# A change to a kernel

A Trainium2 kernel in Tile. Each change is traced through the code before it is run; then its result is given, and at the end why.

## The inputs

From the reference program:

~~~python
D_MODEL = 1024
BATCH = 1
SEQ = 1024
DEPTH = 1
RET_HEADS = 4
RET_DK = 256
RET_DV = 512
RET_CHUNK = 128
RET_QK_W = RET_HEADS * RET_DK
RET_V_W = RET_HEADS * RET_DV
ATT_GROUPS = ((128, 1), (512, 4), (2048, 16))
N_ATT_GROUPS = len(ATT_GROUPS)
ATT_HEADS_PER_GROUP = 4
ATT_HEAD_DIM = 128
ATT_GROUP_W = ATT_HEADS_PER_GROUP * ATT_HEAD_DIM
N_ATT_HEADS = N_ATT_GROUPS * ATT_HEADS_PER_GROUP
REL_BUCKETS = 32
REL_MAX_DIST = 2048
D_FF = 4 * D_MODEL
N_BRANCHES = 2
RMS_EPS = 1e-6
GN_EPS = 1e-5
ROPE_BASE = 10000.0
IN_SIZES = ([RET_QK_W, RET_QK_W, RET_V_W, RET_V_W]
            + [ATT_GROUP_W] * (3 * N_ATT_GROUPS)
            + [D_MODEL] * N_BRANCHES)
IN_COLS = sum(IN_SIZES)
IN_OFFSETS = [sum(IN_SIZES[:i + 1]) for i in range(len(IN_SIZES) - 1)]
kernel_name = "hybrid_retention_dilated_attn_block"
_drawn_inputs = setup_inputs
def setup_inputs(seed: int = 0) -> dict:
    key = jax.random.key(seed)
    ks = jax.random.split(key, 18)
    nrm = jax.random.normal
    f32 = jnp.float32
    return {
        "x": nrm(ks[0], (BATCH, SEQ, D_MODEL), f32),
        "c": nrm(ks[1], (BATCH, D_MODEL), f32),
        "w_ada": nrm(ks[2], (DEPTH, D_MODEL, 6 * D_MODEL), f32) * D_MODEL ** -0.5,
        "b_ada": nrm(ks[3], (DEPTH, 6 * D_MODEL), f32) * 0.02,
        "norm1_g": 1.0 + 0.02 * nrm(ks[4], (DEPTH, D_MODEL), f32),
        "w_in": nrm(ks[5], (DEPTH, D_MODEL, IN_COLS), f32) * D_MODEL ** -0.5,
        "rel_bias": nrm(ks[6], (REL_BUCKETS, N_ATT_HEADS), f32) * 0.5,
        "ret_gn_g": 1.0 + 0.02 * nrm(ks[7], (DEPTH, RET_V_W), f32),
        "ret_gn_b": 0.02 * nrm(ks[8], (DEPTH, RET_V_W), f32),
        "w_ret_out": nrm(ks[9], (DEPTH, RET_V_W, D_MODEL), f32) * RET_V_W ** -0.5,
        "w_att_out": nrm(ks[10], (DEPTH, ATT_GROUP_W, D_MODEL), f32) * ATT_GROUP_W ** -0.5,
        "w_o": nrm(ks[11], (DEPTH, D_MODEL, D_MODEL), f32) * D_MODEL ** -0.5,
        "norm2_g": 1.0 + 0.02 * nrm(ks[12], (DEPTH, D_MODEL), f32),
        "w_ff1": nrm(ks[13], (DEPTH, D_MODEL, D_FF), f32) * D_MODEL ** -0.5,
        "w_ff2": nrm(ks[14], (DEPTH, D_FF, D_MODEL), f32) * D_FF ** -0.5,
        "norm_f_g": 1.0 + 0.02 * nrm(ks[15], (D_MODEL,), f32),
    }
def setup_inputs(seed=0):
    import zlib
    import numpy as np
    out = dict(_drawn_inputs(seed))
    spreads = {}
    factors = {'norm1_g': 5.291,
     'ret_gn_g': 21.418,
     'ret_gn_b': 21.525,
     'norm2_g': 13.749,
     'norm_f_g': 21.063,
     'rel_bias': 14.762}
    for name, (base, spread) in spreads.items():
        noise = np.random.default_rng([zlib.crc32(name.encode()), seed]).standard_normal(out[name].shape)
        drawn = base * np.exp(spread * noise) if base else spread * noise
        out[name] = __import__('jax').numpy.asarray(drawn.astype(out[name].dtype))
    for name, factor in factors.items():
        out[name] = (out[name] * factor).astype(out[name].dtype)
    return out
~~~

## The kernel

This version passes the check below. Parts that the changes do not touch are left out, as marked.

~~~python
import itertools
import math
from contextlib import ExitStack
import numpy as np
import concourse.bass as bass
import concourse.tile as tile
from concourse import mybir
from concourse._compat import with_exitstack
F32 = mybir.dt.float32
F32R = mybir.dt.float32r
AF = mybir.ActivationFunctionType
ALU = mybir.AluOpType
AX = mybir.AxisListType
P = 128
D = 1024
S = 1024
NK = D // P
# ... lines 18 to 28 left out
GATES = tuple(i for i in range(16) if not any(i in c for c in COVER))
# ... lines 30 to 35 left out
CS_MH = 141
# ... lines 37 to 44 left out
class Steps:
# ... lines 46 to 50 left out
        self.marks.append(sum(len(loads) for loads, _, _ in self.steps))
    def add(self, body, loads=(), manual=False):
        self.steps.append((list(loads), body, manual))
# ... lines 54 to 107 left out
def block_kernel(ctx, tc, io, stop=None, dbg=None):
    nc = tc.nc
    ctx.enter_context(tc.manual_schedule())
    def fv(t):
        return t.bitcast(F32)
    dram = ctx.enter_context(tc.tile_pool(name="dram", bufs=1, space=bass.MemoryType.DRAM))
    cst = ctx.enter_context(tc.tile_pool(name="cst", bufs=1))
    wraw = ctx.enter_context(tc.tile_pool(name="wraw", bufs=3))
    whl = ctx.enter_context(tc.tile_pool(name="whl", bufs=3))
# ... lines 117 to 136 left out
    pad = cst.tile([P, 2 * NK], F32, name="ng2")
# ... lines 138 to 142 left out
    mhalf = ct[:, CS_MH:CS_MH + 8]
# ... lines 144 to 147 left out
        lo = whl.tile([P, 1024], F32R, tag="wl", name=raw.name + "l")
# ... lines 149 to 152 left out
    def mm3(outs, w, xs, first, last, skip=False):
# ... lines 154 to 165 left out
    class Blocks:
# ... lines 167 to 171 left out
        def prep(self, *items):
            for q, n in items:
                b11, b12 = self.raw[q, 1][:, :512], self.raw[q, 1][:, 512:]
                b21, b22 = self.raw[q, 2][:, :512], self.raw[q, 2][:, 512:]
# ... lines 176 to 191 left out
        def flush(self):
            if self.low:
                _, _, t, src = self.low
# ... lines 195 to 226 left out
        def run(self, items, sums, before=lambda q, n: None, after=lambda q, n: None, ahead=()):
            for q, n in items:
# ... lines 229 to 232 left out
                while sums and len(self.slots) > 1:
                    self.prep(sums.pop(0))
                self.flush()
                if n not in ahead:
# ... lines 237 to 252 left out
    def x4(name, dt=F32):
        return xpool.tile([P, 1024], dt, tag="x", bufs=26, name=name)
    xt = [x4(f"xt{k}") for k in range(NK)]
    rb1 = x4("rb1")
    onehot = [x4("onehot0"), x4("onehot1")]
    rows = [x4("rows"), onehot[1][:, 384:]]
    brow_d = [dram.tile([12, 384], F32, name=f"browd{g}") for g in range(3)]
    bias_d = [[dram.tile([P, 384], F32, name=f"biasd{g}_{a}") for a in range(4)] for g in range(3)]
    early = {}
    def early_load(k):
        for i in (SC1 + k, SH1 + k):
            early[i] = x4(f"em{i}")
            nc.sync.dma_start(early[i], io["w_ada"][i])
        nc.sync.dma_start(xt[k], io["xT"][k])
# ... lines 267 to 274 left out
    def rstd_of(ss, name, pool):
        nb = ss.shape[1]
        rs = pool.tile([P, 8], F32, tag="rs", bufs=2, name=name + "rs")
        nc.vector.tensor_scalar(rs[:, :nb], ss, 1.0 / D, RMS_EPS, op0=ALU.mult, op1=ALU.add)
        nc.gpsimd.tensor_tensor(rs[:, :nb], rs[:, :nb], mhalf[:, :nb], op=ALU.pow)
# ... lines 280 to 290 left out
    first = {"lows": []}
    def bias_cut(t, g):
        return t[0][:, 384 * g:384 * g + 384] if g < 2 else t[1][:, :384]
    def startup(issue, prepare, limits):
        limits = iter(limits)
        first["release"] = lambda: issue(next(limits))
        crow, orow = x4("crow")[:1], x4("orow")[:1, :P]
        nc.vector.memset(rel[32:33], 1.0)
        nc.vector.memset(orow, 1.0)
        nc.sync.dma_start(crow, io["c"])
        xn = [x4(f"xn{b}") for b in range(NC)]
        for b in range(NC):
            nc.sync.dma_start(xn[b], io["x"][b])
            if b == 1:
                nc.sync.dma_start(rel[:32], io["rel_bias"])
                for g in range(3):
                    nc.sync.dma_start(bias_cut(onehot, g)[:33], io["onehot"][:, 384 * g:384 * g + 384])
            if b == 4:
                nc.sync.dma_start(ct, io["cst"])
                nc.sync.dma_start(vec, io["vec"])
# ... lines 311 to 326 left out
        first["rb"] = [rstd_bcast(rs, 4 * j, 4, f"n1{j}") for j in range(2)]
# ... lines 328 to 332 left out
        first["lows"].pop(0)()
# ... lines 334 to 344 left out
    def mod1(k, parts=(SC1, SH1)):
        for i in parts:
            i += k
            t = early[i]
            nc.vector.scalar_tensor_tensor(t, t, 1.0, cb, op0=ALU.mult, op1=ALU.mult, accum_out=mods[:, i:i + 1])
    def mod_prep(i):
        def prep(raw):
            nc.vector.scalar_tensor_tensor(raw, raw, 1.0, cb, op0=ALU.mult, op1=ALU.mult,
# ... lines 353 to 355 left out
    def mod_load(i):
        return io["w_ada"][i], mod_prep(i)
    def h1_mods(k):
        sh = mods[:, SH1 + k:SH1 + k + 1]
        nc.vector.tensor_add(sh, sh, vec[:, VC_BADA + SH1 + k:VC_BADA + SH1 + k + 1])
        nc.vector.scalar_tensor_tensor(a1[:, k:k + 1], mods[:, SC1 + k:SC1 + k + 1], bs1[:, k:k + 1],
                                       vec[:, VC_N1 + k:VC_N1 + k + 1], op0=ALU.add, op1=ALU.mult)
    def h1_scale(k, j=None):
        ts = slice(0, S) if j is None else slice(512 * j, 512 * j + 512)
        t = xt[k][:, ts]
        nc.vector.scalar_tensor_tensor(t, t, a1[:, k:k + 1], rb1 if j is None else first["rb"][j],
                                       op0=ALU.mult, op1=ALU.mult)
        nc.scalar.activation(hh[k][:, ts], t, AF.Identity, bias=mods[:, SH1 + k:SH1 + k + 1])
    def h1_low(k):
        nc.vector.scalar_tensor_tensor(hl[k], xt[k], mods[:, SH1 + k:SH1 + k + 1], fv(hh[k]),
                                       op0=ALU.add, op1=ALU.subtract)
# ... lines 372 to 379 left out
    def at(gen, n, call):
        for i, _ in enumerate(gen):
# ... lines 382 to 384 left out
    def drain(gen):
        for _ in gen:
            pass
    def weave(main, n, fill, m, lag=0, rest=True):
        done = 0
        for i, _ in enumerate(main):
# ... lines 391 to 395 left out
    ret_ctx = ExitStack()
    R = {}
    def open_ret():
        x_ctx.close()
        R["p"] = ret_ctx.enter_context(tc.tile_pool(name="ret", bufs=1, reuse_waits="tile"))
        R["state"] = R["p"].tile([P, 2, DV], F32, name="state")
        R["sh"] = R["p"].tile([P, 2, DV], F32R, name="stateh")
        R["sl"] = R["p"].tile([P, 2, DV], F32R, name="statel")
    def etile(name, dt=F32):
        return R["p"].tile([P, 1024], dt, tag="E", bufs=12, name=name)
    y_d = dram.tile([P, 4, 8, 512], F32, name="y")
# ... lines 407 to 414 stand in the diff
        nc.gpsimd.dma_start(flat(out), flat(y), accum_op=ALU.add, max_dma_last_dim=8192)
    def weight_sums(t):
        for i, v in enumerate((VC_GNG, VC_GNB)):
# ... lines 418 to 431 stand in the diff
        dma_sum(yt_d["t3"], b12, b22)
        dma_sum(yt_d["t2"], yt_d["t1"], b22)
        dma_sum(yt_d["t4"], yt_d["t2"], b21)
    hd = {}
    NG = H * NC
    qk_d = [dram.tile([P, 4, S], F32, name=f"qkd{h}") for h in range(H)]
    v_d = [dram.tile([P, NC, 2, DV], F32, name=f"vd{h}") for h in range(H)]
    def fetch(i):
        h, c = divmod(i, NC)
        if i > 1:
            hd["qk", i] = R["p"].tile([P, 4, C], F32, tag="qk", bufs=4, name=f"qk{h}{c}")
        elif i == 0:
            t = whl.tile([P, 1024], F32, tag="wl", name="qk01").rearrange("p (a b c) -> p a b c", a=2, b=4)
            for j in range(2):
                hd["qk", j] = t[:, j]
                nc.sync.dma_start(t[:, j], qk_d[0][:, :, j * C:(j + 1) * C])
        if i > 1:
            nc.sync.dma_start(hd["qk", i], qk_d[h][:, :, c * C:(c + 1) * C])
        if i > 0:
            v = R["p"].tile([P, 2, DV], F32R, tag="V", bufs=4, name=f"v{h}{c}")
        else:
            v = whl.tile([P, 1024], F32R, tag="wh", name="v00").rearrange("p (a b) -> p a b", a=2)
        hd["v", i] = v
        nc.sync.dma_start(fv(v), v_d[h][:, c])
    def flat(ps):
        return ps.rearrange("p a b -> p (a b)")
    def jit_qk(i):
        src = hd["qk", i]
        if i > 1:
            t = R["p"].tile([P, 2, 4, C], F32R, tag="j", bufs=2, name=f"j{i}")
        else:
            t = whl.tile([P, 1024], F32R, tag=("wh", "wl")[i], name=f"j{i}")
            t = t.rearrange("p (a b c) -> p a b c", a=2, b=4)
        nc.scalar.copy(t[:, 0], src)
        nc.gpsimd.tensor_sub(t[:, 1], src, fv(t[:, 0]))
        hd["j", i] = t
    def s_kt(i):
# ... lines 469 to 491 left out
        if pk is not None:
# ... lines 493 to 496 left out
            nc.vector.scalar_tensor_tensor(flat(kl), flat(pk), kd, fv(flat(kh)), op0=ALU.mult, op1=ALU.subtract)
# ... lines 498 to 518 left out
    def chunk(h, c, ahead, w=None):
        p = R["p"]
        g = NC * h + c
        if g + 3 < NG:
            fetch(g + 3)
# ... lines 524 to 540 left out
        for i, kv in enumerate(kvs):
            if c == 0:
                nc.vector.tensor_copy(st[:, i, :], kv)
            else:
                nc.vector.scalar_tensor_tensor(st[:, i, :], st[:, i, :], float(GAMMA[h] ** C), kv,
                                               op0=ALU.mult, op1=ALU.add)
        ahead(2)
# ... lines 548 to 559 left out
        if g + 2 < NG:
            jit_qk(g + 2)
# ... lines 562 to 570 left out
        nc.vector.tensor_scalar(gr, ba[:, 1:2], ct[:, CS_QD2 + h:CS_QD2 + h + 1], GN_EPS, op0=ALU.mult, op1=ALU.add)
        nc.gpsimd.tensor_tensor(gr, gr, mhalf[:, 0:1], op=ALU.pow)
        nc.vector.tensor_mul(gr, gr, ct[:, CS_QD + h:CS_QD + h + 1])
        on = p.tile([P, DV], F32, tag="on", bufs=1, name=f"onm{h}{c}")
        nc.vector.tensor_scalar(on, po, ba[:, 0:1], gr, op0=ALU.subtract, op1=ALU.mult)
# ... lines 576 to 583 left out
    va_d = [dram.tile([S, 512], F32, name=f"vad{g}") for g in range(3)]
    aq_d = {(p, g, a): dram.tile([P, S], F32, name=f"aqd{p}{g}{a}") for p in range(2) for g in range(3) for a in range(2)}
    h12_d = [dram.tile([P, 2, 512], F32, name=f"h12d{m}") for m in range(4)]
    av = {}
    def av_k(g, k, w):
# ... lines 589 to 602 left out
        for c in range(NC) if k == NK - 1 else ():
            if c % 2 == 0:
                t = x4(f"avo{g}{c}")
# ... lines 606 to 608 left out
    def split_first(raw):
        hi = whl.tile([P, 1024], F32R, tag="wh", name=raw.name + "h")
        lo = whl.tile([P, 1024], F32R, tag="wl", name=raw.name + "l")
        nc.scalar.copy(hi, raw)
        first["lows"].append(lambda: nc.vector.tensor_sub(lo, raw, fv(hi)))
        return hi, lo
    split_first.weight = True
    def av_first(kk):
        def body(ahead, w):
            for k in (2 * kk, 2 * kk + 1):
                if k == 0:
                    for j, rb in enumerate(first["rb"]):
                        nc.scalar.copy(rb1[:, 512 * j:512 * j + 512], rb)
                if k % 2 == 0:
                    ahead(1)
                if k + 1 < NK:
                    h1_mods(k + 1)
                    h1_scale(k + 1)
                    if first["lows"]:
                        first["lows"].pop(0)()
# ... lines 629 to 631 left out
                    elif k + 2 < NK:
# ... lines 633 to 638 left out
                if k == 3:
                    first["release"]()
# ... lines 641 to 643 left out
                if k == NK - 1:
                    ahead(1)
                    if first["lows"]:
                        first["lows"].pop(0)()
                    nc.sync.dma_start(cs, io["cossin"])
                    nc.sync.dma_start(decay, io["decay"])
        return body
    XA = {}
    for m in range(4):
        XA["11", m] = hh[2 * m][:, :512], hl[2 * m][:, :512]
        XA["21", m] = hh[2 * m + 1][:, :512], hl[2 * m + 1][:, :512]
        XA["22", m] = hh[2 * m + 1][:, 512:], hl[2 * m + 1][:, 512:]
        XA["t4", m] = hh[2 * m][:, 512:], hl[2 * m][:, 512:]
    def sums_of_h(name):
        low = None
        for m in range(4):
# ... lines 660 to 666 left out
            elif name == "t3":
                r = e1
                nc.vector.scalar_tensor_tensor(r, e1, dsh1[:, m:m + 1], o1, op0=ALU.add, op1=ALU.subtract)
            elif name == "t2":
                r = o1
                nc.vector.scalar_tensor_tensor(r, o1, sh, e0, op0=ALU.add, op1=ALU.add)
            else:
                r = o0
                nc.vector.scalar_tensor_tensor(r, o0, sh, o1, op0=ALU.add, op1=ALU.subtract)
            if name != "t4":
                t = x4(f"xa{name}{m}", F32R)
                XA[name, m] = t[:, :512], t[:, 512:]
            if low:
                nc.vector.tensor_sub(low[0], low[1], fv(low[2]))
            hi, lo = XA[name, m]
# ... lines 682 to 684 left out
    def av_step(g, kk):
        def body(w):
# ... lines 687 to 699 left out
            if (g, kk) == (2, 1):
                BA.prep((0, "11"), (0, "s1"))
            if (g, kk) == (2, 2):
                a_load(1, 1)
                a_load(1, 2)
                BA.prep((0, "s3"), (0, "s2"))
# ... lines 706 to 709 left out
    PAIRS = [{"r": r_pairs, "a": a_pairs, "g": g_pairs}[i].pop(0) for i in "rargrargrargrargaa"]
    NA = len(PAIRS)
    OA = {}
    def a_load(q, part):
        pair = PAIRS[q]
        src = io[{"g": "w_gate2", "a": "w_aq"}.get(pair[0]) or f"w_r{pair[1]}"]
        i = 2 * pair[1] + pair[2] if pair[0] == "a" else pair[-1]
        if q == 0 or q % 2 == 0 and part == 2:
            r = x4(f"wa{q}{part}")
# ... lines 719 to 722 left out
    def a_place(kind, name):
        return x4(name, F32R) if kind == "x" else whl.tile([P, 1024], F32R, tag=kind, name=name)
    def a_two(name):
        t = x4(name)
# ... lines 727 to 730 left out
    def a_out(q, n, x, y=None):
        pair = PAIRS[q]
        if q not in OA:
            OA[q] = [x4(f"qa{q}{i}") for i in range(2)]
# ... lines 735 to 739 left out
        elif pair[0] == "a" and pair[1] == 2:
# ... lines 741 to 749 left out
        if n in ("12", "21"):
            if pair[0] == "g":
                dst = gate_d[GATES[2 * pair[1] + i]]
            elif pair[0] == "a":
                dst = aq_d[pair[2], pair[1], i]
            else:
                return
            nc.sync.dma_start(dst, OA[q][i])
    def rotate(q):
        _, t, h = PAIRS[q]
        u, v = BA.t[q]
        for hf in range(2):
            hs = slice(512 * hf, 512 * hf + 512)
            x1, x2, cos, sin = OA[q][0][:, hs], OA[q][1][:, hs], cs[:, 0, hs], cs[:, 1, hs]
            for f, o, x, y in ((nc.vector.tensor_mul, u, x2, sin), (nc.vector.tensor_mul, v, x1, sin),
                               (nc.vector.tensor_mul, x1, x1, cos), (nc.vector.tensor_mul, x2, x2, cos),
                               (nc.vector.tensor_sub, x1, x1, u), (nc.vector.tensor_add, x2, x2, v)):
                f(o, x, y)
                yield
        for i in range(2):
            nc.sync.dma_start(qk_d[h][:, 2 * (t == "k") + i], OA[q][i])
    gate_d = [dram.tile([P, S], F32, name=f"gated{i}") for i in range(16)]
# ... lines 772 to 777 stand in the diff
            BA.prep(sums.pop(0))
        def before(q, n):
            if n == ORDER[0] and q + 2 < NA:
                for part in (1, 2):
# ... lines 782 to 787 stand in the diff
                while turns:
                    drain(turns.pop())
                turns.append(rotate(q))
            if q == NA - 1 and n in ("12", "s4"):
                v_load(n == "s4")
            if q == NA - 1 and n == "22":
                for j in range(2):
                    v_w(0, j)
        BA.run([(q, n) for q in range(NA) for n in ORDER], sums, before, after)
        while turns:
            drain(turns.pop())
        values(ahead)
    VPLAN = {"11": ("11", 1, "a"), "12": ("21", 1, "b"), "s1": ("t1", 1, "c"), "s2": ("t2", -1, "a"),
             "s3": ("t3", -1, "a"), "22": ("t4", -1, "a"), "s4": ("22", 1, "c")}
    VSEQ = [(hp, n) for hp in range(2) for n in VPLAN]
    V = {"post": []}
    def v_place(i, part, j):
        name = f"vw{part}{i}{j}"
        return whl.tile([P, 1024], F32R, tag="w" + part, name=name) if i % 3 == 1 and i < 13 else x4(name, F32R)
    def v_load(i):
# ... lines 808 to 814 stand in the diff
        V["w", i, j] = hi, lo
        V["low", i, j] = lo, hi, sign
    def v_low(i, j):
        lo, hi, sign = V.pop(("low", i, j))
        if sign > 0:
            nc.vector.tensor_sub(lo, fv(lo), fv(hi))
        else:
            nc.vector.scalar_tensor_tensor(lo, fv(lo), -1.0, fv(hi), op0=ALU.mult, op1=ALU.subtract)
    def v_mm(i, p):
        hp, n = VSEQ[i]
        x, _, bank = VPLAN[n]
        new = n in ("11", "12", "s1")
        if new:
            V["ps", bank, p] = ps_s(f"v{bank}{hp}{p}")
        for m in range(4):
            xh, xl = (t[:, p * P:p * P + P] for t in XA[x, m])
            wh, wl = (t[:, 512 * (m % 2):512 * (m % 2) + 512] for t in V["w", i, m // 2])
            mm3([V["ps", bank, p]], (xh, xl), [(wh, wl)], new and m == 0, m == 3, True)
    def v_post(i, p):
        hp, n = VSEQ[i]
        ps = V["ps", VPLAN[n][2], p]
        if n == "11":
            V["r", p] = x4(f"vr{hp}{p}", F32R)
        r1, r2 = (fv(V["r", p])[:, 512 * j:512 * j + 512] for j in range(2))
        if n in ("11", "s2"):
            nc.scalar.copy(r1, ps)
            return
        if n == "s1":
# ... lines 843 to 849 stand in the diff
            nc.vector.scalar_tensor_tensor(t[:, 1], ps, -1.0, fv(t[:, 0]), op0=ALU.mult, op1=ALU.subtract)
        else:
            src, dst = {"12": (r1, r1), "s3": (r2, r2), "s4": (r1, r2)}[n]
            (nc.vector.tensor_sub if n == "s3" else nc.vector.tensor_add)(dst, src, ps)
            nc.scalar.copy(t[:, 0], dst)
            nc.vector.tensor_sub(t[:, 1], dst, fv(t[:, 0]))
        blk = {"12": "11", "s4": "12", "s3": "22", "22": "21"}[n]
        nc.sync.dma_start(v_d[2 * hp + int(blk[0]) - 1][:, p + 4 * (int(blk[1]) - 1)], fv(t))
    def values(ahead):
        last = len(VSEQ) - 1
        for j in range(2):
            v_low(0, j)
        for i, (hp, n) in enumerate(VSEQ):
            if i + 2 <= last:
                v_load(i + 2)
            for p in range(4):
                v_mm(i, p)
                if V["post"]:
                    v_post(*V["post"].pop())
                V["post"].append((i, p))
                if p < 2 and i < last:
                    v_w(i + 1, p)
                    if p:
# ... lines 873 to 890 stand in the diff
            fetch(g)
        s_kt(0)
        banks(False)
    for kk in range(4):
        steps.add(av_first(kk), [(io["w_av"][kk], split_first)], manual=True)
    for g in (1, 2):
        for kk in range(4):
            steps.add(av_step(g, kk), [(io["w_av"][4 * g + kk], split_first if (g, kk) == (1, 0) else split_w)])
    steps.mark()
    steps.add(queries_keys, manual=True)
    later_mods = [G1 + k for k in range(NK)] + [SH2 + k for k in range(NK)] + \
                 [SC2 + k for k in range(NK)] + [G2 + k for k in range(NK)]
    for h in range(H):
        for c in range(NC):
            steps.add((lambda h, c: lambda ahead, *w: chunk(h, c, ahead, *w))(h, c),
                      ([wsplit(io["w_rg"][4 * h + c // 2])] if c % 2 == 0 else []) + [mod_load(later_mods[8 * h + c])],
# ... lines 907 to 910 left out
    def open_att():
        ret_ctx.close()
        r0.close()
        A["r1"] = right_ctx.enter_context(tc.tile_pool(name="right1", bufs=1, side="right", reuse_waits="tile"))
# ... lines 915 to 949 left out
    def bias_load(pair):
        bt = A["p"].tile([P, 1280], F32, tag="bias", name=f"bias{pair}")
        A["bias"] = bt
        for g in range(3):
            for a in range(2):
                src = bias_d[g][2 * pair + a]
                if g < 2:
                    dst = bt[:, 512 * g + 256 * a:512 * g + 256 * a + 256]
                    off, w = 127, 256
                else:
                    dst = bt[:, 1024 + 128 * a:1024 + 128 * a + 128]
                    off, w = 255, 128
                ap = bass.AP(tensor=src.tensor, offset=src.offset + off, ap=[[383, 128], [1, w]])
                nc.sync.dma_start(dst, ap)
# ... lines 964 to 969 left out
    def q_prep(pair, g, a):
        def prep(raw):
            hi, lo = ring(f"qh{pair}{g}{a}"), ring(f"ql{pair}{g}{a}")
            nc.scalar.mul(hi, raw, QSCALE)
            nc.vector.scalar_tensor_tensor(lo, raw, QSCALE, fv(hi), op0=ALU.mult, op1=ALU.subtract)
# ... lines 975 to 977 left out
        hi, lo = ring(f"kh{pair}{g}{a}"), ring(f"kl{pair}{g}{a}")
        src, h_, l_ = by_blocks(ps, g), shaped(hi, g), shaped(lo, g)
# ... lines 980 to 982 left out
    def scores_gen(pair, g, a):
# ... lines 984 to 987 left out
        for bank in SB[g]:
# ... lines 989 to 998 left out
            if all(x[1] == n for x in cols):
# ... lines 1000 to 1002 left out
                elif g == 1:
# ... lines 1004 to 1014 left out
    def scores_end(pair, g, a):
# ... lines 1016 to 1019 left out
        elif g == 1:
# ... lines 1021 to 1031 left out
    def v_rows(pair, g, j):
# ... lines 1033 to 1035 left out
        elif g == 1:
# ... lines 1037 to 1129 left out
    def pv_mm(g, a, bank, pt, acc, seen):
# ... lines 1131 to 1137 left out
        for i, q, k, n in runs:
# ... lines 1139 to 1142 left out
            first = bk not in seen
# ... lines 1144 to 1163 left out
    def pv(pair, *groups):
# ... lines 1165 to 1175 left out
        for item in items:
# ... lines 1177 to 1180 left out
            if len(queue) == 3:
                yield mm(*queue.pop(0))
# ... lines 1183 to 1196 left out
    def att_step(pair, i):
        g, a = combos[i]
        def body(*args):
# ... lines 1200 to 1203 left out
            if i > 0:
                last = combos[i - 1]
                weave(gen, NK, scores_gen(pair, *last), len(SB[last[0]]), lag=2)
            elif pair == 0:
                args[0](1, True)
                for _ in range(4):
# ... lines 1210 to 1222 left out
            if i > 0:
                scores_end(pair, *last)
                if last[1] == 1:
                    stats_out(pair, last[0])
        return body
    def cover_step(pair, n):
        i = COVER[pair][n]
        def body(*args):
# ... lines 1231 to 1240 left out
            elif n == 1:
                drain(at(gen, 4, lambda: v_split(pair, 0)))
            elif n == 2:
# ... lines 1244 to 1257 left out
    for pair in range(2):
        for i, (g, a) in enumerate(combos):
            steps.add(att_step(pair, i),
                      [wsplit(io["w_ak"][g * 4 + 2 * pair + a])] +
                      ([(aq_d[pair, *combos[i - 1]], q_prep(pair, *combos[i - 1]))] if i > 0 else []),
                      manual=i == pair == 0)
        for n in range(len(COVER[pair])):
            more = [(aq_d[pair, *combos[-1]], q_prep(pair, *combos[-1]))] if n == 0 else []
            steps.add(cover_step(pair, n), more + [wsplit(io["w_gate"][len(COVER[0]) * pair + n])], manual=n == 2)
# ... lines 1267 to 1285 left out
    steps.add(gate_step, [wsplit(io["w_gate"][len(COVER[0] + COVER[1])])])
    def open_mh():
        hpool_ctx.close()
        G["mh"] = mh_ctx.enter_context(tc.tile_pool(name="mh", bufs=1, reuse_waits="tile"))
        nc.vector.scalar_tensor_tensor(a2, mods[:, SC2:SC2 + NK], 1.0, vec[:, VC_N2:VC_N2 + NK],
                                       op0=ALU.add, op1=ALU.mult)
# ... lines 1292 to 1323 left out
    RPLAN = {"11": ("11", -1, "a"), "s1": ("t1", 1, "c"), "s2": ("t2", 1, "a"), "s4": ("22", 1, "c"),
             "s3": ("t3", -1, "a"), "12": ("21", 1, "b"), "22": ("t4", -1, "a")}
    RSEQ = [(n, c) for n in RPLAN for c in range(2)]
    Q = {"ps": {}, "post": [], "last": [], "todo": []}
# ... lines 1328 to 1330 left out
        src = y_d[:, YB.index(b)] if b in YB else yt_d[b]
# ... lines 1332 to 1340 left out
    def r_low(*now):
        Q["last"].append(now)
        if len(Q["last"]) > 1 or not now:
            lo, hi, sign = Q["last"].pop(0)
            if sign > 0:
                nc.vector.tensor_sub(lo, fv(lo), fv(hi))
            else:
                nc.vector.scalar_tensor_tensor(lo, fv(lo), -1.0, fv(hi), op0=ALU.mult, op1=ALU.subtract)
    def r_flush():
        while Q["last"]:
            lo, hi, sign = Q["last"].pop(0)
            if sign > 0:
                nc.vector.tensor_sub(lo, fv(lo), fv(hi))
            else:
# ... lines 1355 to 1364 stand in the diff
        if i == 0:
            return G["p"].tile([P, 1024], F32R, tag="g0", bufs=8, name=name)
        if i % 3 == 1:
            return whl.tile([P, 1024], F32R, tag="w" + part, name=name)
        return A["r1"].tile([P, 1024], F32R, tag="att", bufs=8, name=name)
    def r_w(i, s):
        lo, hi = Q["w", i, s], r_place(i, "h", s)
        nc.scalar.copy(hi, fv(lo))
        r_low(lo, hi, 1.0)
        Q["w", i, s] = hi, lo
    def r_mm(i, p):
        n, c = RSEQ[i]
        bank = RPLAN[n][2]
        new = n in ("11", "s1", "12") and c == 0
        if new and bank != "c":
            Q["ps", bank, p] = ps_s(f"ro{bank}{p}")
        hi, lo = Q["w", i, p // 2]
# ... lines 1382 to 1384 left out
    def r_post(n, p):
# ... lines 1386 to 1388 left out
        if n == "s1":
# ... lines 1390 to 1393 left out
        dst = {"11": e[:, :512], "12": e[:, :512], "s2": e[:, 512:], "s4": e[:, 512:]}.get(n)
        if n[0] == "s" and n in ("s1", "s3"):
            dst = o[:, 512:]
        if n in ("11", "s1", "s2"):
            nc.scalar.copy(dst, ps)
        else:
            (nc.vector.tensor_add if n == "12" else nc.vector.tensor_sub)(dst, dst, ps)
# ... lines 1401 to 1407 left out
    def r_final(blk, p):
# ... lines 1409 to 1411 left out
        if blk == "21":
            nc.vector.scalar_tensor_tensor(ga, Q["ps", "a", p], -1.0, ga, op0=ALU.mult, op1=ALU.mult)
# ... lines 1414 to 1429 left out
    DONE = {"s4": "12", "s3": "22", "12": "11"}
    def ret_out(ahead):
# ... lines 1432 to 1434 left out
        for i, (n, c) in enumerate(RSEQ):
# ... lines 1436 to 1442 left out
            for p in range(4):
                r_mm(i, p)
                if Q["post"]:
                    r_post(*Q["post"].pop())
# ... lines 1447 to 1450 left out
                elif p > 1 and i + 2 < len(RSEQ):
# ... lines 1452 to 1456 left out
                if i == len(RSEQ) - 1:
# ... lines 1458 to 1462 left out
                    if p == 1:
                        ahead(1)
# ... lines 1465 to 1470 left out
    for j in range(4):
        steps.add(att_out_step(j), [wsplit(io["w_att_out"][j])])
    steps.add(ret_out, manual=True)
    def x1_load(f, src=None):
        t = G["p"].tile([P, S], F32, tag="g0", bufs=8, name=f"x1{'r' if src else ''}_{f}")
        nc.sync.dma_start(t, (src or io["xT"])[f])
# ... lines 1477 to 1487 left out
    def wo_step(hf, f):
        def body(w):
# ... lines 1490 to 1510 left out
            nc.vector.scalar_tensor_tensor(x, ps, mods[:, G1 + f:G1 + f + 1], x, op0=ALU.mult, op1=ALU.add)
# ... lines 1512 to 1514 left out
    x1_d = [dram.tile([P, S], F32, name=f"x1d{f}") for f in range(8)]
    X = {}
    EARLY = {(0, 4): ((0, "11"), (1, "11")), (0, 5): ((0, "12"), (1, "12")), (0, 6): ((0, "s1"), (0, "s3")),
             (0, 7): ((1, "s1"), (1, "s3")), (1, 0): ((0, "s2"), (0, "s4")), (1, 1): ((1, "s2"), (1, "s4")),
             (1, 6): ((0, "22"),), (1, 7): ((1, "22"),)}
    def h2_first(ks):
        def low():
            k, t, lo, hi = G.pop("h2low")
            nc.vector.scalar_tensor_tensor(lo, t, mods[:, SH2 + k:SH2 + k + 1], fv(hi), op0=ALU.add, op1=ALU.subtract)
        for k in ks:
            t = G["x1", k][:, :512]
            nc.vector.scalar_tensor_tensor(t, t, a2[:, k:k + 1], G["rb"], op0=ALU.mult, op1=ALU.mult)
# ... lines 1527 to 1595 left out
    def x_split(name, m, src, pool, tag, bufs, k=None):
# ... lines 1597 to 1606 left out
        nc.scalar.activation(hi, src, AF.Identity, bias=sh)
        return lambda: nc.vector.scalar_tensor_tensor(lo, src, sh, fv(hi), op0=ALU.add, op1=ALU.subtract)
    def ff1(ahead):
# ... lines 1610 to 1663 left out
        def t4(m):
# ... lines 1665 to 1712 left out
    B = {"low": [], "ps": {}, "post": []}
# ... lines 1714 to 1741 left out
        lo = B["x", i, j]
# ... lines 1743 to 1748 left out
    def b_w(i, p):
        c, n = SEQ[i]
        b11, b12, b21, b22 = (B[c, b, p // 2][:, 512 * (p % 2):512 * (p % 2) + 512] if (c, b, p // 2) in B else None
# ... lines 1752 to 1759 left out
            nc.vector.tensor_add(src, *{"s1": (b21, b22), "s2": (src, b11), "s4": (src, b12)}[n])
        else:
            src = {"11": b11, "12": b12, "22": b22}[n]
        hi, lo = mh(f"w2h{i}{p}"), mh(f"w2l{i}{p}")
        b_split(hi, lo, src)
        B["w", i, p] = hi, lo
    def b_mm(i, p):
        c, n = SEQ[i]
        bank = PLAN[n][1]
        if n in ("11", "s1", "12"):
            B["ps", bank, p] = ps_s(f"f2{bank}{i}{p}")
        ps, (wh, wl) = B["ps", bank, p], B["w", i, p]
        for m in range(4):
            mm3([ps], (wh[:, m * P:m * P + P], wl[:, m * P:m * P + P]), [B["x", i, m // 2][m % 2]],
                m == 0 and n in ("11", "s1", "12"), m == 3, True)
    def b_post(i, p):
        _, bank, (r, t), sign = PLAN[SEQ[i][1]]
# ... lines 1777 to 1779 left out
        nc.vector.scalar_tensor_tensor(x, B["ps", bank, p], g, x, op0=ALU.mult, op1=ALU.add)
    def second_ahead(n):
# ... lines 1782 to 1787 left out
        elif n == "s1":
# ... lines 1789 to 1792 left out
        elif n == "s3":
# ... lines 1794 to 1796 left out
        elif n == "12":
            for p in range(4):
                b_w(1, p)
        elif n == "22":
            b_load(1)
    def ff2_blocks(ahead):
        for i, (c, n) in enumerate(SEQ):
# ... lines 1804 to 1809 left out
            if c + 1 < NS:
                for b in {"s3": ("11", "21"), "12": ("12",), "22": ("22",)}.get(n, ()):
                    for s in range(2):
                        b_raw(c + 1, b, s)
            if i == len(SEQ) - 2:
                first["release"]()
            for p in range(4):
# ... lines 1817 to 1821 left out
                if B["post"]:
                    b_post(*B["post"].pop())
                B["post"].append((i, p))
                if i == len(SEQ) - 1 and p == 1:
                    b_flush()
                    ahead(1)
        b_flush()
        b_post(*B["post"].pop())
# ... lines 1830 to 1836 left out
    def ff2(c, j):
        def body(w):
            xs = [halves(*M["a", 4 * c + k]) for k in range(4)]
            for f in range(2):
# ... lines 1841 to 1843 left out
                for hf in range(2):
                    x = G["x1", i][:, 512 * hf:512 * hf + 512]
                    nc.vector.scalar_tensor_tensor(x, ps[hf], mods[:, G2 + i:G2 + i + 1], x, op0=ALU.mult, op1=ALU.add)
# ... lines 1847 to 1858 left out
    def ff2_last(r, j):
        t0, n = RUNS[r]
        hs = slice(t0, t0 + n)
        def body():
            for i in (2 * j, 2 * j + 1):
# ... lines 1864 to 1868 left out
                nc.vector.scalar_tensor_tensor(x, ps, mods[:, G2 + i:G2 + i + 1], x, op0=ALU.mult, op1=ALU.add)
# ... lines 1870 to 1891 left out
    def fin_out(r, tiles):
        t0, n = RUNS[r]
        hs = slice(t0, t0 + n)
        for i in tiles:
# ... lines 1896 to 1898 left out
            nc.vector.scalar_tensor_tensor(o[:, i % 2, :], G["x1", i][:, hs], vec[:, VC_NF + i:VC_NF + i + 1],
                                           G["rb", r], op0=ALU.mult, op1=ALU.mult)
            if i % 2 == 1:
                nc.sync.dma_start(io["out"][i - 1:i + 1].rearrange("f p t -> p f t")[:, :, hs], o)
# ... lines 1903 to 1910 left out
    steps.add(ff1, manual=True)
    steps.add(ff2_blocks, manual=True)
    behind = []
    for c in range(2 * NS, 7):
        for j in range(4):
            steps.add(ff2(c, j), [wsplit(io["w_ff2"][4 * (c - 2 * NS) + j])] + behind)
            behind = [(a_d[4 * c + 4 + j], a_prep(4 * c + 4 + j))]
    for r in range(3):
        for j in range(4):
            steps.add(ff2_last(r, j), behind + [(io["w_ff2"][28 - 8 * NS + j], last_prep(j))] if r == 0 else [])
# ... lines 1921 to 1926 left out
def _cols(w):
    k, n = w.shape
    return np.ascontiguousarray(w.reshape(k // P, P, n // P, P).transpose(2, 1, 0, 3)).reshape(n // P, P, -1)
def _pairs(w):
    k, n = w.shape
    t = w.reshape(k // 256, 2, P, n // 256, 2, P).transpose(3, 4, 2, 1, 0, 5)
    return np.ascontiguousarray(t).reshape(n // P, P, -1)
def _k4(w):
    k = w.shape[0]
    t = w.reshape(k // 512, 4, P, 4, 2, P).transpose(0, 3, 2, 4, 1, 5)
    return np.ascontiguousarray(t).reshape(k // 512 * 4, P, 1024)
def _quads(w):
    k = w.shape[0]
    t = w.reshape(k // 1024, 4, 2, P, 2, 2, 2, P).transpose(0, 6, 2, 4, 3, 5, 1, 7)
# ... lines 1941 to 1950 stand in the diff
    t = w.reshape(NK // kk, kk, P, n, width).transpose(3, 0, 2, 1, 4)
    return np.ascontiguousarray(t).reshape(n * (NK // kk), P, 1024)
def _vec(v):
    return np.asarray(v).reshape(-1, P).T
def _constants():
    f = np.float32
    half = 128
    inv = (f(10000.0) ** (-np.arange(half, dtype=f) / f(half))).astype(f)
    ang = inv[:, None] * np.arange(S, dtype=f)[None, :]
    cossin = np.stack([np.cos(ang), np.sin(ang)], axis=1).astype(f)
    cst = np.zeros((P, CS_W), f)
    decay = np.zeros((P, H * C), f)
    cst[:, CS_ID:CS_ID + P] = np.eye(P, dtype=f)
    i = np.arange(C, dtype=np.float64)
    for h in range(H):
        lg = math.log(GAMMA[h])
        decay[:, h * C:(h + 1) * C] = \
            np.where(i[None, :] >= i[:, None], np.exp(-lg * (i[:, None] + 1)), 0.0) / 16.0
        cst[:, CS_KDEC + h] = np.exp(lg * (C - 1 - i)) / 16.0
        cst[:, CS_QD + h] = np.exp(lg * (i + 1))
        cst[:, CS_QD2 + h] = np.exp(2 * lg * (i + 1))
    cst[:, CS_ONE] = 1.0
    cst[:, CS_MH:CS_MH + 8] = -0.5
    def bucket(d):
        large = 16 + (np.log(np.maximum(d, 1).astype(f) / f(16)) / f(math.log(2048 / 16)) * f(16)).astype(np.int32)
        return np.where(d < 16, d, np.minimum(large, 31))
    onehot = np.zeros((33, 3, 384), f)
    y = np.arange(384)
    m = 255 - y
    for g, (win, dil) in enumerate(GROUPS):
        if g < 2:
            ok, dist = (m >= 0) & (m <= 128), np.clip(m, 0, 128) * dil
        else:
            ok, dist = (m >= 0) & (m <= 127) & (m % 2 == 0), np.clip(m, 0, 127) // 2 * dil
        onehot[bucket(dist), g, y] = 1.0
        onehot[32, g, ~ok] = NEG
    return {"cossin": cossin, "cst": cst, "decay": decay, "onehot": onehot.reshape(33, -1)}
def pack(x, c, w_ada, b_ada, norm1_g, w_in, rel_bias, ret_gn_g, ret_gn_b,
         w_ret_out, w_att_out, w_o, norm2_g, w_ff1, w_ff2, norm_f_g):
    A = np.asarray
    w = A(w_in)[0]
    att = w[:, 6144:10752].reshape(1024, 3, 3, 512)
    gates = lambda js: np.concatenate([w[:, 10752 + P * j:10752 + P * j + P] for j in js], axis=1)
    a = {
        "xT": np.ascontiguousarray(A(x)[0].T).reshape(NK, P, S),
        "c": A(c).reshape(1, D),
        "x": A(x)[0].reshape(NC, P, D),
        "w_ada": np.ascontiguousarray(A(w_ada)[0].T).reshape(48, P, D),
        "vec": np.ascontiguousarray(np.concatenate(
# ... lines 2000 to 2004 left out
        "w_rv": _vblocks(w[:, 2048:4096]),
        "w_rg": _cols(w[:, 4096:6144]),
        "w_aq": _pairs(att[:, :, 0].reshape(1024, 1536)),
        "w_ak": _cols(att[:, :, 1].reshape(1024, 1536)),
        "w_av": _vcols(att[:, :, 2].reshape(1024, 1536), 512),
        "w_gate": _cols(gates(i for c in COVER for i in c)),
        "w_gate2": _pairs(gates(GATES)),
        "w_ret_out": _blocks(A(w_ret_out)[0]),
# ... lines 2013 to 2020 left out
def kernel(**inputs):
# ... lines 2022 to 2025 left out
    arrays, io = {}, {}
    for name, a in packed.items():
        arrays[f"in_{name}_dram"] = a
        io[name] = nc.dram_tensor(f"in_{name}_dram", a.shape, mybir.dt.from_np(a.dtype), kind="ExternalInput").ap()
    io["out"] = nc.dram_tensor("out_0_dram", (NK, P, S), F32, kind="ExternalOutput").ap()
    with tile.TileContext(nc) as tc:
        block_kernel(tc, io)
    r = _run(nc, [arrays], core_ids=[0])
    out = r.results[0]["out_0_dram"].reshape(D, S)
    return np.ascontiguousarray(out.T).reshape(1, S, D)
~~~

## The check

Each version is built for the chip and then run in the instruction-level simulator with its race detector on. The run must end, and the outputs must be finite and agree with the reference within bounds. A version can fail by a data race, a semaphore race, a deadlock, NaN or inf, wrong values, a read of memory that it has not written, or a refusal by the build. The simulator fills memory that was never written with NaN and refuses most reads of bytes that still belong to an earlier tile. Tile gives a tile its slot at its first write; tiles of one tag take their slots in the order in which the code first writes them, while other ready work may be reordered; a deadlock over slots is found when the kernel is built.

## Change 1, to the kernel above

~~~diff
--- before.py
+++ after.py
@@ -407,8 +407,15 @@
     yt_d = {n: dram.tile([P, 8, 512], F32, name=f"y{n}") for n in ("t1", "t2", "t3", "t4")}
     YB = ("11", "12", "21", "22")
     WN = ("11", "12", "22", "s1", "s2", "s3", "s4")
-    wv_d = {n: dram.tile([P, 4, 1024], F32, name=f"wrv{n}") for n in WN}
-    ws_d = {n: dram.tile([P, 4, 1024], F32, name=f"wro{n}") for n in WN}
+    wv_d = {n: [dram.tile([P, 1024], F32, name=f"wrv{n}{j}") for j in range(4)] for n in WN}
+    ws_d = {n: [dram.tile([P, 1024], F32, name=f"wro{n}{j}") for j in range(4)] for n in WN}
+    WB = {"s1": 2, "s3": 2, "11": 0, "12": 1, "22": 3}
+    copies = [(d, src, n, j) for d, src in ((wv_d, "w_rv"), (ws_d, "w_ret_out"))
+              for ns in (("s1", "s3"), ("11",), ("12",), ("22",)) for j in range(4) for n in ns]
+    def copy_block():
+        if copies:
+            d, src, n, j = copies.pop(0)
+            nc.sync.dma_start(d[n][j], io[src][WB[n], j])
     def dma_sum(out, x, y):
         flat = lambda t: t.rearrange("p a b -> p (a b)").rearrange("p (a b) -> p a b", b=2048)
         nc.gpsimd.dma_start(flat(out), flat(x))
@@ -418,14 +425,17 @@
             nc.vector.tensor_copy(gnv[i][:, :16], vec[:, v:v + 16])
             nc.vector.tensor_scalar_mul(gnv[i][:, 16:], vec[:, v:v + 16], -1.0)
         nc.gpsimd.tensor_tensor(pad[:, NK:NK + 1], fv(t)[:, :1], mhalf[:, :1], op=ALU.mult)
-        for dst, src in ((wv_d, io["w_rv"]), (ws_d, io["w_ret_out"])):
-            b11, b12, b21, b22 = (src[i] for i in range(4))
-            dma_sum(dst["s1"], b21, b22)
-            dma_sum(dst["s3"], b21, b11)
-            dma_sum(dst["s2"], dst["s1"], b11)
-            dma_sum(dst["s4"], dst["s2"], b12)
-            for n, b in (("11", b11), ("12", b12), ("22", b22)):
-                nc.gpsimd.dma_start(dst[n], b)
+        def add(out, x):
+            nc.gpsimd.dma_start(out, x, accum_op=ALU.add, max_dma_last_dim=8192)
+        for d, src in ((wv_d, io["w_rv"]), (ws_d, io["w_ret_out"])):
+            for j in range(4):
+                s1, s2, s3, s4 = (d[f"s{i}"][j] for i in (1, 2, 3, 4))
+                add(s1, src[3, j])
+                add(s3, src[0, j])
+                nc.gpsimd.dma_start(s2, s1)
+                add(s2, src[0, j])
+                nc.gpsimd.dma_start(s4, s2)
+                add(s4, src[1, j])
     def result_sums():
         b11, b12, b21, b22 = (y_d[:, i] for i in range(4))
         dma_sum(yt_d["t1"], b11, b12)
@@ -772,6 +782,8 @@
     BA = Blocks("qa", XA, ["x"] * 4 + ["wh", "wl"] * 3, lambda kind: True, a_place, a_two, a_temps, a_out)
     def queries_keys(ahead):
         sums_of_h("t4")
+        for _ in range(4):
+            copy_block()
         weight_sums(XA["t4", 3][1])
         sums = [(q, n) for q in range(NA) for n in ORDER][4:]
         while len(BA.slots) > 1:
@@ -782,6 +794,8 @@
                     a_load(q + 2, part)
         turns = []
         def after(q, n):
+            if n in ("s1", "s2", "12"):
+                copy_block()
             if turns:
                 next(turns[0], None) or None
             if n == ORDER[-1] and PAIRS[q][0] == "r":
@@ -808,7 +822,7 @@
         hp, n = VSEQ[i]
         for j in range(2):
             lo = V["w", i, j] = v_place(i, "l", j)
-            nc.sync.dma_start(fv(lo), wv_d[n][:, 2 * hp + j])
+            nc.sync.dma_start(fv(lo), wv_d[n][2 * hp + j])
     def v_w(i, j):
         lo, hi, sign = V["w", i, j], v_place(i, "h", j), float(VPLAN[VSEQ[i][1]][1])
         nc.scalar.activation(hi, fv(lo), AF.Copy, scale=sign)
@@ -843,7 +857,9 @@
             nc.scalar.mul(r2, ps, -1.0)
             return
         t = V["r", p].rearrange("p (a b) -> p a b", a=2)
-        if n != "s4":
+        if n != "s4" and i > len(VSEQ) - 4:
+            t = x4(f"vo{i}{p}", F32R).rearrange("p (a b) -> p a b", a=2)
+        elif n != "s4":
             t = wraw.tile([P, 2, DV], F32R, tag="raw", name=f"vo{i}{p}")
         if n == "22":
             nc.scalar.mul(t[:, 0], ps, -1.0)
@@ -873,18 +889,18 @@
                         v_low(i + 1, 0)
                 if p == 2 and i < last:
                     v_low(i + 1, 1)
+                if i == last - 2 and p == 2:
+                    fetch(0)
+                if i == last - 2 and p == 3:
+                    first["release"]()
+                if i == last - 1 and p in (1, 2):
+                    jit_qk(p - 1)
                 if i == last - 1 and p == 3:
-                    fetch(0)
+                    ahead(2)
                 if i == last and p == 0:
                     for m in range(4):
                         nc.gpsimd.dma_start(hh[2 * m][:, 512:], h12_d[m][:, 0])
                         nc.gpsimd.dma_start(hl[2 * m][:, 512:], h12_d[m][:, 1])
-                    first["release"]()
-                if i == last and p == 1:
-                    jit_qk(0)
-                    jit_qk(1)
-                if i == last and p == 2:
-                    ahead(2)
         v_post(*V["post"].pop())
         open_ret()
         for g in (1, 2):
@@ -1355,10 +1371,9 @@
                 nc.vector.scalar_tensor_tensor(lo, fv(lo), -1.0, fv(hi), op0=ALU.mult, op1=ALU.subtract)
     def r_w_load(i):
         n, c = RSEQ[i]
-        src = ws_d[n]
         for s in range(2):
             lo = r_place(i, "l", s)
-            nc.sync.dma_start(fv(lo), src[:, 2 * c + s])
+            nc.sync.dma_start(fv(lo), ws_d[n][2 * c + s])
             Q["w", i, s] = lo
     def r_place(i, part, s):
         name = f"rw{part}{i}{s}"
@@ -1941,10 +1956,10 @@
     return np.ascontiguousarray(t).reshape(-1, P, 1024)
 def _blocks(w):
     t = _quads(w).reshape(2, 4, 2, P, 1024).transpose(1, 3, 0, 2, 4)
-    return np.ascontiguousarray(t).reshape(4, P, 4, 1024)
+    return np.ascontiguousarray(t.reshape(4, P, 4, 1024).transpose(0, 2, 1, 3))
 def _vblocks(w):
     t = w.reshape(4, 2, P, 2, 2, 512).transpose(4, 1, 2, 3, 0, 5)
-    return np.ascontiguousarray(t).reshape(4, P, 4, 1024)
+    return np.ascontiguousarray(t.reshape(4, P, 4, 1024).transpose(0, 2, 1, 3))
 def _vcols(w, width):
     n = w.shape[1] // width
     kk = 1024 // width
~~~

### Trace

1. The hunks, in order.
- Hunk 1: `wv_d` and `ws_d` become, per name, lists of four DRAM tiles of [P, 1024]. `WB`, the `copies` list and `copy_block` are added; each call pops one plain `nc.sync` DMA.
- Hunk 2: `weight_sums` loses its plain copies from the inputs into s1, s3, 11, 12 and 22. It keeps accumulating DMAs on gpsimd, plus copies s1→s2 and s2→s4, for j = 0..3 and both tensors.
- Hunk 3: `queries_keys` calls `copy_block` four times before `weight_sums`.
- Hunk 4: `after` calls it for n in s1, s2, 12.
- Hunks 5 and 8: loads index the new lists, by `2 * hp + j` and `2 * c + s`.
- Hunk 6: late `vo` tiles move from tag raw of `wraw` to tag x.
- Hunk 7: `fetch(0)`, `release`, `jit_qk` and `ahead(2)` move earlier in `values`.
- Hunk 9: `_blocks` and `_vblocks` return (4, 4, P, 1024).

2. Shapes. `io[src][WB[n], j]` indexes (4, 4, P, 1024) and gives [P, 1024], the shape of `d[n][j]`. The host transpose (0, 2, 1, 3) moves the block index ahead of the partition, so block j holds what `dst[:, j]` held. `WB` gives s1 and s3 index 2, which is b21. Adding `src[3, j]` (b22) to s1 and `src[0, j]` (b11) to s3 matches the old sums; s2 = s1 + b11 and s4 = s2 + b12 match too. The arithmetic is right once the base copies are in place.

3. Order of `copies`. The comprehension runs tensor, then name group, then j, then n. The wv entries are s1[0], s3[0], s1[1], s3[1], s1[2], s3[2], s1[3], s3[3], then 11, 12 and 22 with four each: 20. The `ws_d` entries follow at 20..39, with s1[0] of `ws_d` at index 20.

4. Are there enough calls to use up the list? Four calls come first, and the pair string "rargrargrargrargaa" gives NA = 18. `after` calls for three of the names per q, so up to 54 more if `ORDER` holds all three; its line is left out. Only 36 entries remain, and `if copies:` makes extra calls harmless. Nothing is left uncopied on that reading.

5. Who writes s1[j] before `weight_sums` accumulates onto it? The code is `for _ in range(4): copy_block()` and then `weight_sums(XA["t4", 3][1])`. By step 3 the four calls write `wv_d` s1[0], s3[0], s1[1] and s3[1]. `weight_sums` has no yield in its printed body, so it issues everything in one go.
- Trip wv, j = 0: `add(s1, src[3, j])` finds s1[0] written. Good.
- Trip wv, j = 1: s1[1] and s3[1] are written. Good.
- Trip wv, j = 2: `add(s1, src[3, 2])` targets `wv_d["s1"][2]`, whose copy is entry 4 and is issued only from `after`, inside `BA.run`, later in the code.
- Trips wv j = 3 and all four of ws: the same, with ws s1[0] copied only at entry 20.

6. Could dependency tracking still put the copy first? Tile orders accesses of one tile by the order in which the code traces them. The accumulate on s1[2] is traced first and the sync copy second, so the edge makes the copy wait for the accumulate, not the reverse. The sync queue being free earlier does not help, because that edge holds it. Under `tc.manual_schedule()` the code order on each engine is kept all the more.

7. Does the accumulate read its destination? The Trainium skill's page "DMA: Bandwidth & Descriptors" says an accumulating DMA reads its destination and writes it later. So `add(s1, src[3, 2])` reads `wv_d["s1"][2]`, a separate bufs=1 DRAM tile with its own name that nothing has written. The simulator fills such memory with NaN, so the read yields NaN.

8. Does a later copy repair it? `nc.gpsimd.dma_start(s2, s1)` takes the bad s1[2] into s2[2] immediately afterwards, and s4[2] comes from s2[2]. `copies` names only s1, s3, 11, 12 and 22, so s2 and s4 are never rewritten. The late copies then set s1[2] and s3[2] to plain b21 without the added block. For `wv_d`, j = 2 and 3 are read at hp = 1, so `v_load` for (1, "s2") would load NaN; for `ws_d` every j is affected. The damage reaches the output.

9. The wait that went away: previously `dma_sum(dst["s1"], b21, b22)` issued the plain copy into `out` before its own accumulate, in one helper. The change split the pair, and only two of eight (tensor, j) trips still have the copy ahead.

10. The `vo` move. last = 13, so `i > len(VSEQ) - 4` is i > 10. i = 11 is s3 and i = 12 is 22, both with hp = 1. Eight tiles of tag x at [P, 1024] F32R replace raw tiles of the same size, and `.rearrange` to (2, 512) fits. Each is read by the DMA to `v_d`, after which its slot frees; the pool closes in `open_ret`, after the last `v_post`. The full count of live x tiles cannot be formed, and nothing printed shows it exceeding 26.

11. The moved `fetch(0)` at i = 11. It reads `v_d[0][:, 0]`, block "11", written by `v_post` for (0, "12") at i = 1. `qk_d[0]` is written by `rotate`, drained before `values(ahead)`. Its wl and wh tiles follow those of `v_place` at i = 1, 4, 7 and 10; i = 13 uses `x4` by `i < 13`. `jit_qk(0)` and `jit_qk(1)` at i = 12 take one wh and one wl, after both `hd["qk", 0..1]` exist. With three buffers per tag, v00 and j0, or qk01 and j1, leave one slot for the split made by `ahead(2)`; that line closes the place as far as shown.

12. Load and layout uses. `wv_d[n][2 * hp + j]` is at most index 3, and `ws_d[n][2 * c + s]` likewise. In bounds.

13. Weighing. The one fault found is certain on every schedule: from the third wv trip on, an accumulating DMA reads a DRAM tile with no earlier write. It is met in `queries_keys`, well before any output. NaN follows from it, but the unwritten read is met first; the remaining doubt is whether the simulator names the read or the resulting NaN. The forecast is a failure by reading memory that was never written.

Verdict before the run: it reads memory that it has not written, or goes out of bounds (chance of passing: 4 in 100).

### Result

The version produced NaN or inf.

~~~text
NonfiniteError: wrvs12_157 has 131072 nan elements, 100%
~~~

## Trying a fix

Step 5 found this fault. `wrvs12_157` is `wv_d["s1"][2]`, name `wrv` + `s1` + `2`, and 131072 is 128 * 1024, the whole tile. A repair must trace both base copies of each j before its sums; issuing the sums from `copy_block` keeps the copies spread out.

~~~diff
--- before.py
+++ after.py
@@ -417,4 +417,11 @@
             d, src, n, j = copies.pop(0)
             nc.sync.dma_start(d[n][j], io[src][WB[n], j])
+            if n == "s3":
+                s1, s2, s3, s4 = (d[f"s{i}"][j] for i in (1, 2, 3, 4))
+                for out, x in ((s1, io[src][3, j]), (s3, io[src][0, j])):
+                    nc.gpsimd.dma_start(out, x, accum_op=ALU.add, max_dma_last_dim=8192)
+                for out, x, b in ((s2, s1, 0), (s4, s2, 1)):
+                    nc.gpsimd.dma_start(out, x)
+                    nc.gpsimd.dma_start(out, io[src][b, j], accum_op=ALU.add, max_dma_last_dim=8192)
     def dma_sum(out, x, y):
         flat = lambda t: t.rearrange("p a b -> p (a b)").rearrange("p (a b) -> p a b", b=2048)
@@ -426,15 +433,4 @@
             nc.vector.tensor_scalar_mul(gnv[i][:, 16:], vec[:, v:v + 16], -1.0)
         nc.gpsimd.tensor_tensor(pad[:, NK:NK + 1], fv(t)[:, :1], mhalf[:, :1], op=ALU.mult)
-        def add(out, x):
-            nc.gpsimd.dma_start(out, x, accum_op=ALU.add, max_dma_last_dim=8192)
-        for d, src in ((wv_d, io["w_rv"]), (ws_d, io["w_ret_out"])):
-            for j in range(4):
-                s1, s2, s3, s4 = (d[f"s{i}"][j] for i in (1, 2, 3, 4))
-                add(s1, src[3, j])
-                add(s3, src[0, j])
-                nc.gpsimd.dma_start(s2, s1)
-                add(s2, src[0, j])
-                nc.gpsimd.dma_start(s4, s2)
-                add(s4, src[1, j])
     def result_sums():
         b11, b12, b21, b22 = (y_d[:, i] for i in range(4))
@@ -783,7 +779,7 @@
     def queries_keys(ahead):
         sums_of_h("t4")
+        weight_sums(XA["t4", 3][1])
         for _ in range(4):
             copy_block()
-        weight_sums(XA["t4", 3][1])
         sums = [(q, n) for q in range(NA) for n in ORDER][4:]
         while len(BA.slots) > 1:
~~~

In `copies`, s3[j] directly follows s1[j], so both bases are traced before their sums, and Tile then orders the accumulates and the copies into s2 and s4. All 40 entries fit in 4 + 54 calls if `ORDER` holds the three names. The new risk is Pool work waiting on sync copies between blocks, though every wait points backwards in the code. A fault in the moved `fetch(0)` or `vo` tiles, hidden until now, weighs more. Chance of passing: 80 in 100.

The patched version passed the check.

The run confirms that tracing each j's base copies before its sums removes the NaN, and that the moved `fetch(0)`, `jit_qk` and `vo` lines hide no second fault in the simulator; the patched version was not run on a chip. The patch cures the order. It gives up the single batch of sums in `weight_sums`. Placing `weight_sums` before the four calls, so that the `pad` operation still precedes the sums on Pool, was not tested alone. That all 40 entries are used rests on the left-out `ORDER`.

## Why change 1 failed

The deciding rules are that an accumulating DMA reads its destination (the Trainium skill's page "DMA: Bandwidth & Descriptors") and that the simulator fills unwritten memory with NaN (the stated check). Before the change, `dma_sum` issued the plain copy into `out` ahead of its own accumulate, so Tile ordered the two.

A chip would compute wrong values (not run). Stale DRAM would enter s2 and s4, which `copies` never rewrites, and the later copies would leave s1 and s3 as plain b21.

The trace in hindsight. The forecast of a failure and its cause were right; the kind it named, a read of unwritten memory, was not, as the result is NaN. Steps 3 and 5 decided it, and both hold.

Step 13 is false in "the unwritten read is met first": the message is a NonfiniteError on the tile that the accumulate wrote. Step 7's "the read yields NaN" was the true account.

Recounted and sound: 40 entries, 36 left after four calls, 18 pairs, two good trips of eight.

Step 4 rests on the left-out `ORDER`. Step 6's "kept all the more" is a guess about the builder, though the message fits the order it gives. Step 8's "The damage reaches the output" was not run. The room that steps 10 and 11 could not close for the moved tiles is borne out by the pass of the patched version.

To carry over. When the plain copies that seed accumulating DMAs are split off into a paced queue, count, for each accumulate, the entries popped before it in the code, and check that its destination tile's own copy is among them.
